# A change to a kernel

A Trainium2 kernel in raw Bass. Each change is traced through the code before it is run; then its result is given, and at the end why.

## The inputs

From the reference program:

~~~python
D_MODEL = 2048
BATCH = 1
SEQ = 256
DEPTH = 1
N_MEM = 256
MLA_HEADS = 16
QK_NOPE_DIM = 128
QK_ROPE_DIM = 64
V_HEAD_DIM = 128
KV_LORA_RANK = 512
QK_HEAD_DIM = QK_NOPE_DIM + QK_ROPE_DIM
SOFTMAX_SCALE = QK_HEAD_DIM ** -0.5
ROPE_THETA = 10000.0
Q_BLOCK = 128
LRU_WIDTH = D_MODEL
LRU_BLOCKS = 16
LRU_BLOCK_DIM = LRU_WIDTH // LRU_BLOCKS
LRU_CONV_WIDTH = 4
LRU_C = 8.0
X_HEADS = 4
X_HEAD_DIM = 128
D_FF = 5632
FFN_CONV_WIDTH = 3
EPS = 1e-6
Q_COLS = MLA_HEADS * QK_HEAD_DIM
IN_SIZES = (Q_COLS, KV_LORA_RANK, QK_ROPE_DIM, LRU_WIDTH, LRU_WIDTH, D_MODEL, D_MODEL)
IN_COLS = sum(IN_SIZES)
IN_SPLIT_IDX = tuple(int(v) for v in np.cumsum(IN_SIZES)[:-1])
kernel_name = "hybrid_mla_rglru_gated_merge_layer"
~~~

The reference program's inputs, by name, type and shape:

~~~text
x: float32 [1, 256, 2048]
mem: float32 [1, 256, 2048]
positions: int32 [1, 256]
g_pre_mix: float32 [1, 2048]
g_post_mix: float32 [1, 2048]
w_in: float32 [1, 2048, 11840]
g_ckv: float32 [1, 512]
w_ukv: float32 [1, 512, 4096]
w_o_mla: float32 [1, 2048, 2048]
w_conv_lru: float32 [1, 4, 2048]
b_conv_lru: float32 [1, 2048]
w_rg: float32 [1, 16, 128, 128]
b_rg: float32 [1, 16, 128]
w_ig: float32 [1, 16, 128, 128]
b_ig: float32 [1, 16, 128]
lru_lambda: float32 [1, 2048]
w_o_lru: float32 [1, 2048, 2048]
w_out: float32 [1, 2048, 2048]
g_pre_x: float32 [1, 2048]
g_post_x: float32 [1, 2048]
g_mem: float32 [1, 2048]
w_cq: float32 [1, 2048, 512]
w_ck: float32 [1, 2048, 512]
w_cv: float32 [1, 2048, 512]
w_co: float32 [1, 512, 2048]
g_pre_ffn: float32 [1, 2048]
g_post_ffn: float32 [1, 2048]
w_up: float32 [1, 2048, 11264]
w_fconv: float32 [1, 3, 11264]
b_fconv: float32 [1, 11264]
w_down: float32 [1, 5632, 2048]
~~~

## The kernel

This version passes the check below. Parts that the changes do not touch are left out, as marked.

~~~python
from contextlib import ExitStack
import concourse.bass as bass
from concourse import mybir
F32 = mybir.dt.float32
F32R = mybir.dt.float32r
I32 = mybir.dt.int32
ALU = mybir.AluOpType
ACT = mybir.ActivationFunctionType
AX = mybir.AxisListType.X
P = 128
D = 2048
T = 256
KT = D // P
# ... lines 14 to 21 left out
EPS = 1e-6
SLOTS = 4
LEAD = 2
OFF_CKV = HEADS * QH
OFF_LX = OFF_CKV + RANK + ROPE
OFF_LY = OFF_LX + D
OFF_GM = OFF_LY + D
OFF_GL = OFF_GM + D
X_GROUPS = [(0, 1), (1, 1), (2, 2), (4, 4), (8, 4), (12, 4)]
X_GROUP = [n for n, (_, count) in enumerate(X_GROUPS) for _ in range(count)]
CKV_BANKS = [3, 7]
# ... lines 33 to 39 stand in the diff
SCALE = QH ** -0.5
TERMS = [(0, 0), (1, 0), (0, 1)]
XSCALE = 128 ** -0.5
Q_ORDER = [1, 2, 0]
NEG = -1e30
G_PRE_MIX, G_POST_MIX, G_PRE_X, G_POST_X, G_MEM, G_PRE_FFN, G_POST_FFN, B_CONV = range(0, 128, 16)
W_CONV, B_RG, B_IG, LAM, G_CKV = 128, 192, 208, 224, 240
W_F, B_F = 256, 640
class Phase:
    def __init__(self, after, trips, ends, crosses=True):
# ... lines 50 to 54 left out
        self.used, self.done, g = [], [], 0
        for e in ends:
            self.done += [g + j + 1 for j in range(e)]
# ... lines 58 to 75 left out
class Tally:
    def __init__(self, eng, sem):
        self.eng, self.sem, self.n, self.off = eng, sem, 0, 0
    def mark(self, ins):
        ins.then_inc(self.sem, 1)
        self.n += 1
        return ins
    def now(self):
        return self.off + self.n
    def wait(self):
        self.eng.wait_ge(self.sem, self.now())
    def link(self, ins):
        self.mark(ins)
        self.wait()
# ... lines 90 to 108 left out
def build(nc, a, out):
# ... lines 110 to 120 left out
    with ExitStack() as ctx:
        def sb(name, shape, dt=F32):
            return ctx.enter_context(nc.sbuf_tensor(name, shape, dt))
        def sem(name):
            return ctx.enter_context(nc.semaphore(name))
        raw = sb("raw", [P, SLOTS, 2048])
        wsp = sb("wsp", [P, SLOTS, 2, 2048], F32R)
        hsp = sb("hsp", [P, KT, 2 * T], F32R)
        asp = sb("asp", [P, KT, 2 * T], F32R)
        big_a = sb("big_a", [P, KT, T])
        big_b = sb("big_b", [P, KT, T])
        scr = sb("scr", [P, 4096])
        cr = sb("cr", [P, 4, T])
        par = sb("par", [P, 6 * P])
        ident = sb("ident", [P, P])
        ones = sb("ones", [P, P])
        mask = sb("mask", [P, 3 * P])
        pos_i = sb("pos_i", [P, T], I32)
        invf = sb("invf", [P, 1])
        cur = sb("cur", [P, 512])
        st = sb("st", [P, 96])
        nst = sb("nst", [P, 4, 20])
        ps = ctx.enter_context(nc.psum_tensor("ps", [P, 8, 512], F32))
        def s(c, n=1):
            return scr[:, c * T:(c + n) * T]
        a_tok = big_a[:, :, :].rearrange("p (m k) t -> p m (k t)", m=2)
        b_tok = big_b[:, :, :].rearrange("p (m k) t -> p m (k t)", m=2)
        out_sb = raw[:, 0:2, :]
        x3_tok, y_tok = a_tok, b_tok
        g_row, sq_junk = raw[:, 2, :], raw[:, 3, :]
        yg = scr[:, :].rearrange("p (m d) -> p m d", m=2)
        ckv_tok = scr[:, 0:4 * T].rearrange("p (m d) -> p m d", m=2)
        ckv_junk = [s(8, 2), s(10, 2)]
        ckv_diag, x_diag = ([cur[:, n * P:(n + 1) * P] for n in at] for at in ((0, 1), (2, 3)))
# ... lines 155 to 171 left out
        junk, junk3 = ([scr[:, n * T:(n + 2) * T] for n in at] for at in ((0, 2), (12, 14)))
# ... lines 173 to 178 left out
        landed = [sem(f"landed{n}") for n in range(SLOTS)]
        hi_done, lo_done, gemm_step = sem("hi_done"), sem("lo_done"), sem("gemm_step")
        cross_done, tile_out = sem("cross_done"), sem("tile_out")
        dve_self, pool_self = sem("dve_self"), sem("pool_self")
        x_in = [sem(f"x_in{n}") for n in range(len(X_GROUPS))]
        x_rows_in = [sem(f"x_rows_in{m}") for m in range(2)]
        par_in, pos_in, gate_w_in, mem_in, x2_in = (
            sem(n) for n in ("par_in", "pos_in", "gate_w_in", "mem_in", "x2_in"))
        out_stored = sem("out_stored")
        consts_made, mask_made = sem("consts_made"), sem("mask_made")
        lam_exp, kv_cur = sem("lam_exp"), sem("kv_cur")
        g_in0, par_ready = sem("g_in0"), sem("par_ready")
        x_sq, x_hi, x_lo, x_diag_made, x_row_mm, x_row_out = (
            sem(n) for n in ("x_sq", "x_hi", "x_lo", "x_diag_made", "x_row_mm", "x_row_out"))
        first_in = [sem(f"first_in{c}") for c in range(2)]
        first_hi, first_lo = sem("first_hi"), sem("first_lo")
        h_scaled, h_hi, h_lo = sem("h_scaled"), sem("h_hi"), sem("h_lo")
        ckv_mm, ckv_sq, ckv_out, ckv_scaled, ckv_turned, ckv_hi, ckv_lo = (
            sem(n) for n in ("ckv_mm", "ckv_sq", "ckv_out", "ckv_scaled", "ckv_turned", "ckv_hi", "ckv_lo"))
        var_ready, root_ready = sem("var_ready"), sem("root_ready")
        angle_ready, table_ready = sem("angle_ready"), sem("table_ready")
        rot_done, roped = sem("rot_done"), sem("roped")
        scores_done, neg_max, exps_done, sums_inv, probs_ready, probs_turned, probs_copied, pv_done, o_hi, o_lo = (
            sem(n) for n in ("scores_done", "neg_max", "exps_done", "sums_inv", "probs_ready", "probs_turned",
                             "probs_copied", "pv_done", "o_hi", "o_lo"))
        conv_done, gates_mm, gates_act, lru_t, lru_root, lru_a, lru_scan, y_act, hrg, hrg_hi, hrg_lo = (
            sem(n) for n in ("conv_done", "gates_mm", "gates_act", "lru_t", "lru_root", "lru_a", "lru_scan",
                             "y_act", "hrg", "hrg_hi", "hrg_lo"))
        lru_rc = sem("lru_rc")
        merged_out, m_turned, m_hi, m_lo = sem("merged_out"), sem("m_turned"), sem("m_hi"), sem("m_lo")
        mem_sq, mem_cols_in, mem_hi, mem_lo, mem_diag_made, mem_row_mm, mem_row_out = (
            sem(n) for n in ("mem_sq", "mem_cols_in", "mem_hi", "mem_lo", "mem_diag_made", "mem_row_mm", "mem_row_out"))
        rms_ready = sem("rms_ready")
        g_mix_in, wo_mm, wo_sq, wo_gain = (sem(n) for n in ("g_mix_in", "wo_mm", "wo_sq", "wo_gain"))
# ... lines 213 to 219 stand in the diff
        dn_done, y_out, g_in = sem("dn_done"), sem("y_out"), sem("g_in")
        fin_sq, fin_out = sem("fin_sq"), sem("fin_out")
        def wo_ready(eng, n):
            if n % 4 == 3:
                eng.wait_ge(gemm_step, PH_WO.g0 + 8 * (n // 4 + 1))
            else:
                eng.wait_ge(wo_mm, 3 * (n // 4) + n % 4 + 1)
        def co_ready(eng, n):
# ... lines 228 to 231 left out
        def wo_cols(n):
            return n // 2 % 2, slice((n // 4) * 1024 + (n % 2) * 512, (n // 4) * 1024 + (n % 2 + 1) * 512)
        def quarter(b):
            return slice(b * 512, (b + 1) * 512)
# ... lines 236 to 239 left out
        def load_rows(eng, m):
            eng.dma_start(a_tok[:, m, :], x_tok[:, m, :]).then_inc(x_rows_in[m], 16)
# ... lines 242 to 244 left out
        def xst(h, n):
            at = 64 + 8 * h + 2 * n
            return st[:, at:at + 2]
        def col(base, m):
            return par[:, bass.ds(m + base, 1)]
        def piece_size(ph, i, c):
            if ph is PH_A:
                return 2 * (RANK + ROPE) if c < ph.n else 8 * QH
            if ph is PH_Q0 and c < ph.n:
                return 8 * QH
            last = isinstance(i, int) and i == ph.trips - 1
            if (ph is PH_Q and not (last and c >= ph.n)) or (ph is PH_UKV and last and c >= ph.n):
# ... lines 257 to 271 left out
        def _(sp):
            def piece(ph, i, c, k, cols, src):
# ... lines 274 to 276 left out
                dst = raw[:, slot, 0:k * cols].rearrange("p (k c) -> p k c", k=k)
# ... lines 278 to 345 left out
            for c in range(4):
                piece(PH_CO, 0, c, 1, D, w_co[:, c:c + 1, :])
# ... lines 348 to 357 left out
            sp.dma_start(g_row, a["g_post_ffn"].to_broadcast([P, D])).then_inc(g_in, 16)
            for m in range(2):
                for b in range(4):
                    sp.wait_ge(fin_out, 4 * m + b + 1)
                    cols = slice(b * 512, (b + 1) * 512)
                    sp.dma_start(out_tok[:, m, cols], out_sb[:, m, cols]).then_inc(out_stored, 16)
            sp.wait_ge(out_stored, 128)
        @block.tensor
        def _(pe):
# ... lines 367 to 445 left out
            def turn(src_tok, k, bank, col, done):
                for m in range(2):
                    mm = pe.transpose(ps[:, bank, col + m * P:col + (m + 1) * P], src_tok[:, m, k * P:(k + 1) * P], ident[:, :])
                mm.then_inc(done, 1)
# ... lines 450 to 491 left out
            def turn_ckv():
# ... lines 493 to 495 left out
                for j in range(RT):
                    for m in range(2):
                        at = (j % 2) * T + m * P
# ... lines 499 to 583 left out
            for i in range(PH_OM.trips):
                for c in range(8):
                    token_piece(PH_OM, i, c, asp, [0, 1, 2, 3])
# ... lines 587 to 609 left out
            def turn_merged(ks):
                for k in ks:
# ... lines 612 to 615 left out
                    turn(a_tok, k, 4 + k // 2 % 4, (k % 2) * T, m_turned)
            def o_lru(i):
                last = isinstance(i, int) and i == PH_OL.trips - 1
                for c in range(8):
                    if c == 4:
                        pe.wait_ge(hrg_lo, KT)
                    token_piece(PH_OL, i, c, hsp if c < 4 else asp, [0, 1, 2, 3])
# ... lines 623 to 628 left out
            for p in range(16):
# ... lines 630 to 633 left out
                for m, k in [(m, k) for m in range(2) for k in pair] if p == 0 else [(m, k) for k in pair for m in range(2)]:
                    if p == 0 and k == 0:
                        pe.wait_ge(tile_out, PH_OL.t_end - 2 + 2 * m)
                    for b in range(2):
                        at = (k % 2) * 1024 + b * 512
                        mm = rows_mm(4 * (p // 8) + 2 * m + b, hsp, k, m, p % 4, slice(at, at + 512), k == 0, k == KT - 1)
# ... lines 640 to 644 left out
            def turn_x2(c):
                for k in X2_TURNS[c]:
# ... lines 647 to 650 left out
                    turn(a_tok, k, 4 + k // 2 % 4, (k % 2) * T, x2_turned)
# ... lines 652 to 654 left out
            for u in range(2):
                wide_unit(PH_CK, 0, u, asp, between=turn_x2)
# ... lines 657 to 665 left out
            def x_turn(h):
                pe.wait_ge(probs_ready, 32 + 2 * (h + 1))
                for m in range(2):
                    for q in range(2):
                        mm = pe.transpose(ps[:, 4 + h, m * T + q * P:m * T + (q + 1) * P],
                                          XP[h][:, q, m * P:(m + 1) * P], ident[:, :])
# ... lines 672 to 680 left out
            for c in range(4):
                arrive(PH_CV, 0, c)
                u, h = c // 2, c % 2
                for m in range(2):
# ... lines 685 to 689 left out
                    for k in range(8):
                        f, l = h == 0 and k == 0, h == 1 and k == 7
                        token_tile(PH_CV, 2 * u + m, m, lambda _, two, k=k: rhs(k, two), 8 * h + k, 1, asp, f, l,
# ... lines 693 to 702 left out
            def co(c, m, bs=range(4)):
                arrive(PH_CO, 0, c)
                pe.wait_ge(o_lo, HEADS // 2 + (XH if m else c + 1))
                for b in bs:
                    if (c, m) == (0, 0) and b % 2 == 0:
                        pe.wait_ge(tile_out, PH_CV.t_end - 2 + b)
                    mm = rows_mm(4 * m + b, hsp, c, m, c, quarter(b), c == 0, c == 3)
                    if c == 3 and (m, b) != (1, 3):
                        mm.then_inc(co_mm, 1)
                if m and bs[-1] == 3:
# ... lines 713 to 726 stand in the diff
                for _ in range(count):
                    pe.matmul(ps[:, 1, 0:P], ident[:, :], ident[:, :], start=True, stop=True)
            co(0, 0)
            x_pv(2)
            x_pv(3)
            co(1, 0)
            co(0, 1)
            co(1, 1)
            for m in range(2):
                for b in range(4):
                    for c in (2, 3):
                        co(c, m, [b])
# ... lines 739 to 752 stand in the diff
                        pe.wait_ge(x3_lo, k + 1)
                    def rr_sum():
                        pe.wait_ge(diag_made, 2)
                        for m in range(2):
                            mm = pe.matmul(ps[:, 4, m * P:(m + 1) * P], ones[:, :], diag[m], start=True, stop=True)
                        mm.then_inc(rr_mm, 1)
                    wide_unit(up, i, 0, asp, ready=x3_ready if first else None)
                    wide_piece(up, i, 2, asp)
                    if first:
                        rr_sum()
                    wide_piece(up, i, 3, asp)
# ... lines 764 to 769 left out
                def dn_mm(c, k, m, b, first, last):
                    return rows_mm(4 * m + b, hsp, k, m, c, quarter(b), first, last)
# ... lines 772 to 804 left out
        def _(act):
            act.dma_start(par[:, 0:KT], a["tables"][:, 0:KT]).then_inc(g_in0, 16)
            load_half(act, 0, 0)
            def root(n, out_, in_, scale=1.0):
                act.wait_ge(var_ready, n)
                act.activation(out_, in_, ACT.Sqrt, scale=scale).then_inc(root_ready, 1)
            def hi(ph, i, c):
# ... lines 812 to 816 left out
                elif not isinstance(i, int) or ph.g(i, 0) > 0:
# ... lines 818 to 820 left out
                act.activation(wsp[:, p0 % SLOTS, 0, 0:n], raw[:, p0 % SLOTS, 0:n], ACT.Copy).then_inc(hi_done, 1)
            def cross(ph, i, j, slot=None, bank=None, scaled=None, scale=1.0):
                slot = j % 4 if slot is None else slot
                bank = j % 4 if bank is None else bank
                act.wait_ge(gemm_step, ph.g(i, ph.done[j]))
                if not isinstance(i, int) or ph.t(i, j) >= 3:
                    act.wait_ge(tile_out, ph.t(i, j) - 2)
                if scaled is not None:
                    act.wait_ge(up_ready, scaled)
                act.activation(cr[:, slot, :], ps[:, bank, T:2 * T], ACT.Copy, scale=scale).then_inc(cross_done, 1)
            def gate(ph, i, j, bank, dst, scale=1.0):
                act.wait_ge(gemm_step, ph.g(i, ph.done[j]))
                act.wait_ge(tile_out, ph.t(i, j))
                act.activation(dst, ps[:, bank, :], ACT.Sigmoid, scale=scale).then_inc(tile_out, 1)
            act.wait_ge(consts_made, 1)
            act.activation(st[:, 95:96], ones[:, 0:1], ACT.Sqrt)
            def x_high(ks):
                for k in ks:
                    act.wait_ge(x_in[X_GROUP[k]], 16)
                    act.activation(hsp[:, k, 0:T], big_b[:, k, :], ACT.Copy, scale=par[:, G_PRE_MIX + k:G_PRE_MIX + k + 1]).then_inc(x_hi, 1)
            def x_square(m):
                act.wait_ge(x_rows_in[m], 16)
                act.activation(a_tok[:, m, :], a_tok[:, m, :], ACT.Square, accum_out=nst[:, 3, 8 + m:9 + m]).then_inc(x_sq, 1)
            def half_high(c, k):
                act.wait_ge(landed[c] if k else first_in[c], 16)
                cols = slice(k * half, (k + 1) * half)
                act.activation(wsp[:, c, 0, cols], raw[:, c, cols], ACT.Copy).then_inc(hi_done if k else first_hi, 1)
# ... lines 848 to 861 left out
            root(1, nst[:, 3, 10:12], nst[:, 3, 8:10])
            cross(PH_A, 0, 0, slot=3, bank=4)
            for m in range(2):
# ... lines 865 to 868 left out
                act.activation(ckv_junk[m], ps[:, CKV_BANKS[m], :], ACT.Square, accum_out=nst[:, 2, 8 + m:9 + m]).then_inc(ckv_sq, 1)
            hi(PH_Q0, 0, 2)
            root(2, nst[:, 2, 10:12], nst[:, 2, 8:10])
            def half_turn(src):
                for at in (0, 64):
                    for to, frm in ((at, at + 32), (at + 32, at)):
                        act.activation(ROTT[to:to + 32, :], src[frm:frm + 32, :], ACT.Copy).then_inc(rot_done, 1)
            hi(PH_Q0, 0, 3)
            act.wait_ge(par_in, 16)
            for j in range(RT):
                act.wait_ge(ckv_turned, j - j % 2 + 2)
                act.activation(asp[:, j, 0:T], ps[:, 5 + j // 2, (j % 2) * T:(j % 2 + 1) * T], ACT.Copy,
                               scale=par[:, G_CKV + j:G_CKV + j + 1]).then_inc(ckv_hi, 1)
# ... lines 882 to 898 left out
            def attention(u, ph, i, between):
# ... lines 900 to 913 left out
                for e in range(2):
                    act.wait_ge(probs_turned, u * 2 + e + 1)
                    act.activation(PT[e], ps[:, 5 + 2 * e, 0:384], ACT.Copy).then_inc(probs_copied, 1)
# ... lines 917 to 919 left out
                act.activation(asp[:, bass.ds(u * 2, 2), 0:T], ps[:, 6, :].rearrange("p (e t) -> p e t", e=2),
                               ACT.Copy).then_inc(o_hi, 1)
# ... lines 922 to 926 left out
            def gm_gates(i, half):
                for m in range(2):
                    gate(PH_GM, i, 2 * half + m, [1, 2, 0, 3][2 * half + m], a_tok[:, m, quarter(2 * i + half)],
                         scale=nst[:, 3, 14 + m:15 + m])
            act.wait_ge(par_ready, 2)
            act.activation(st[:, 48:64], st[:, 32:48], ACT.Exp, scale=-1.0).then_inc(lam_exp, 1)
            attention(HEADS // 2 - 1, PH_GM, 0, lambda part: part and gm_gates(0, 0))
            for m in range(2):
                act.dma_start(b_tok[:, m, :], mem_tok[:, m, :]).then_inc(mem_in, 16)
# ... lines 936 to 944 left out
            for i in range(PH_OM.trips):
                for c in range(8):
                    hi(PH_OM, i, c + LEAD)
                    if i == 0 and c < 2:
                        act.wait_ge(mem_in, 32)
                        act.activation(scr[:, 2048:4096], b_tok[:, c, :], ACT.Square, accum_out=st[:, c:c + 1]).then_inc(mem_sq, 1)
# ... lines 951 to 955 left out
                    if (i, c) in H_PAIRS:
                        n = H_PAIRS.index((i, c))
                        act.wait_ge(h_scaled, n + 1)
                        act.activation(hsp[:, 2 * n:2 * n + 2, 0:T], HT[n % 2], ACT.Copy).then_inc(h_hi, 1)
# ... lines 960 to 963 left out
            def y_hi(i):
                for e in range(2):
                    act.wait_ge(hrg, i * 2 + e + 1)
                    act.activation(asp[:, bass.ds(i * 2 + e, 1), 0:T].rearrange("p a t -> p (a t)"), YY[e],
                                   ACT.Copy).then_inc(hrg_hi, 1)
            def lru(i):
# ... lines 970 to 979 left out
                for e in range(2):
                    act.wait_ge(gates_mm, i * 2 + e + 1)
                    for g, (buf, b) in enumerate(((RG, B_RG), (IG, B_IG))):
                        act.activation(buf[e], ps[:, 4 + e, g * T:(g + 1) * T], ACT.Sigmoid,
                                       bias=par[:, bass.ds(i * 2 + b + e, 1)]).then_inc(gates_act, 1)
                for e in range(2):
                    act.wait_ge(gates_act, i * 4 + 2 * e + 2)
                    act.activation(TH[e], RG[e], ACT.Tanh, scale=par[:, bass.ds(i * 2 + LAM + e, 1)]).then_inc(lru_t, 1)
                for e in range(2):
                    act.wait_ge(lru_t, i * 2 + e + 1)
                    act.activation(SQT[e], TH[e], ACT.Sqrt, scale=4.0).then_inc(lru_root, 1)
# ... lines 991 to 998 left out
            def merged_hi(ks):
                for k in ks:
                    act.wait_ge(m_turned, k - k % 2 + 2)
                    act.activation(hsp[:, k, 0:T], ps[:, 4 + k // 2 % 4, (k % 2) * T:(k % 2 + 1) * T], ACT.Copy).then_inc(m_hi, 1)
            def o_lru(i):
                first, last = (isinstance(i, int) and i == n for n in (0, PH_OL.trips - 1))
                for c in range(8):
                    hi(PH_OL, i, c + LEAD)
                    if first and c == 0:
                        y_hi(PH_LRU.trips - 1)
                        act.dma_start(g_res, a["g_post_mix"].to_broadcast([P, D])).then_inc(g_mix_in, 16)
# ... lines 1010 to 1019 left out
            def mem_high(ks):
                for k in ks:
                    act.activation(asp[:, k, 0:T], big_b[:, k, :], ACT.Copy, scale=par[:, G_MEM + k:G_MEM + k + 1]).then_inc(mem_hi, 1)
            def square(out_, in_, norm, m, b):
                return act.activation(out_, in_, ACT.Square, accum_out=nst[:, norm, 4 * m + b:4 * m + b + 1])
# ... lines 1025 to 1031 left out
            def root2(n, norm, ms):
                root(n, nst[:, norm, 10 + ms.start:10 + ms.stop], nst[:, norm, 8 + ms.start:8 + ms.stop])
            for p in range(16):
# ... lines 1035 to 1043 left out
                if p == 4:
                    act.wait_ge(m_lo, KT)
                    act.dma_start(a_tok, x_tok).then_inc(x2_in, 16)
                if p == 8:
                    wo_square(range(4))
            def x2_high(ks):
                for k in ks:
                    act.wait_ge(x2_turned, k - k % 2 + 2)
                    act.activation(hsp[:, k, 0:T], ps[:, 4 + (k // 2) % 4, (k % 2) * T:(k % 2 + 1) * T], ACT.Copy,
                                   scale=par[:, G_PRE_X + k:G_PRE_X + k + 1]).then_inc(x2_hi, 1)
            def x2_square(ns):
                for n in ns:
# ... lines 1056 to 1059 left out
                    square(junk[n % 2], a_tok[:, m, quarter(b)], 1, m, b).then_inc(x2_sq, 1)
            for c in range(4):
                hi(PH_CK, 0, c + LEAD)
                if c == 0:
                    wo_square(range(4, 8))
                    root2(4, 0, slice(0, 2))
                    act.wait_ge(wo_gain, 8)
                    act.dma_start(g_res, a["g_post_x"].to_broadcast([P, D])).then_inc(g_x_in, 16)
# ... lines 1068 to 1071 left out
            for c in range(4):
# ... lines 1073 to 1082 left out
                if c == 2:
                    root2(5, 1, slice(0, 2))
            def x_exps(h):
                act.wait_ge(neg_max, HEADS + h + 1)
                for q in range(2):
                    act.activation(XP[h][:, q, :], ps[:, 4 + h, q * T:(q + 1) * T], ACT.Exp,
                                   bias=xst(h, 1)[:, q:q + 1], scale=nst[:, 1, 16 + q:17 + q], accum_out=xst(h, 2)[:, q:q + 1]).then_inc(exps_done, 1)
            def x_copy(h):
                act.wait_ge(probs_turned, HEADS + h + 1)
                act.activation(XP[h], ps[:, 4 + h, :].rearrange("p (m t) -> p m t", m=2), ACT.Copy).then_inc(probs_copied, 1)
            def co_hi(h):
                act.wait_ge(pv_done, HEADS // 2 + h + 1)
                act.activation(hsp[:, h, 0:T], ps[:, 4 + h, 0:T], ACT.Copy).then_inc(o_hi, 1)
            for c in range(4):
                hi(PH_CV, 0, c + LEAD)
                if c == 1:
                    for h in range(XH):
                        x_exps(h)
                    for e in range(2):
                        cross(PH_CV, 0, e, scale=st[:, 26 + e:27 + e])
                if c == 2:
                    for h in range(XH):
                        x_copy(h)
            for h in range(2):
                co_hi(h)
            for e in range(2):
                cross(PH_CV, 0, 2 + e, scale=st[:, 26 + e:27 + e])
            hi(PH_CO, 0, 2)
            for h in range(2, XH):
                co_hi(h)
# ... lines 1113 to 1120 stand in the diff
                if m:
                    act.wait_ge(x3_sq, 1)
                else:
                    act.wait_ge(co_gain, 8)
                act.activation(x3_junk, a_tok[:, m, :], ACT.Square, accum_out=nst[:, 3, 8 + m:9 + m]).then_inc(x3_sq, 1)
            hi(PH_CO, 0, 4)
            hi(PH_CO, 0, 5)
            for m in range(2):
                for b in range(4):
                    co_ready(act, 4 * m + b)
# ... lines 1131 to 1137 stand in the diff
            x3_square(0)
            hi(PH_UP[0], 0, 3)
            x3_square(1)
            for n, ((f0, fn), up, dn) in enumerate(zip(GROUPS, PH_UP, PH_DN)):
                def up_round(i, first=False):
                    def bias(v):
                        for e in range(2):
                            act.wait_ge(up_ready, i * 4 + 2 * f0 + 2 * v + e + 1)
                            m = i * 2 + f0 + e + v * FT
                            act.activation(UC[2 * v + e], UR[2 * v + e], ACT.Identity, scale=col(W_F + 2 * P, m),
                                           bias=col(B_F, m)).then_inc(up_bias, 1)
# ... lines 1149 to 1155 left out
                    if first:
                        root2(8, 3, slice(0, 2))
                        hi(up, i, 4)
                        hi(up, i, 5)
                    bias(0)
# ... lines 1161 to 1168 left out
                    bias(1)
                    for e in range(2):
                        act.wait_ge(hid_out, i * 2 + f0 + e + 1)
                        act.activation(hsp[:, bass.ds(i * 2 + e, 1), 0:T].rearrange("p a t -> p (a t)"), HID[e],
                                       ACT.Copy).then_inc(hid_hi, 1)
# ... lines 1174 to 1191 left out
        def _(dve):
# ... lines 1193 to 1201 left out
            def add(ph, i, j, dst, slot=None, bank=None):
                slot = j % 4 if slot is None else slot
                bank = j % 4 if bank is None else bank
                dve.wait_ge(cross_done, ph.x(i, j) + 1)
                return dve.tensor_tensor(dst, ps[:, bank, 0:T], cr[:, slot, :], ALU.add)
            def tile_at(buf, m):
                return buf[:, bass.ds(m, 1), :].rearrange("p a t -> p (a t)")
            def small_rms(n, src_sem, count):
                dve.wait_ge(src_sem, count)
                dve.tensor_scalar(st[:, 2:4], st[:, 0:2], 1.0 / D, EPS, ALU.mult, ALU.add).then_inc(var_ready, 1)
                dve.wait_ge(root_ready, n)
                newton(st[:, 2:4], st[:, 4:6], st[:, 6:8], st[:, 26:28])
            def newton(v, root_, r0, r):
                own.link(dve.reciprocal(r0, root_))
                own.link(dve.tensor_tensor(r, r0, r0, ALU.mult))
                own.link(dve.tensor_tensor(r, r, v, ALU.mult))
                own.link(dve.tensor_scalar(r, r, -0.5, 1.5, ALU.mult, ALU.add))
                ins = dve.tensor_tensor(r, r, r0, ALU.mult)
# ... lines 1220 to 1223 left out
            def tok_rms(n, norm, ms, sq_sem, count):
                v, root_, r0, r = (nst[:, norm, at + ms.start:at + ms.stop] for at in (8, 10, 12, 14))
                dve.wait_ge(sq_sem, count)
                own.link(dve.tensor_reduce(v, nst[:, norm, 0:8].rearrange("p (m b) -> p m b", m=2)[:, ms, :], AX, ALU.add))
                dve.tensor_scalar(v, v, 1.0 / D, EPS, ALU.mult, ALU.add).then_inc(var_ready, 1)
                dve.wait_ge(root_ready, n)
# ... lines 1230 to 1235 left out
            def half_low(c, k):
                dve.wait_ge(hi_done if k else first_hi, c + 1)
                cols = slice(k * half, (k + 1) * half)
                dve.tensor_tensor(wsp[:, c, 1, cols], raw[:, c, cols], wsp[:, c, 0, cols].bitcast(F32),
# ... lines 1240 to 1242 left out
            own.link(dve.tensor_scalar(hsp[:, 0, 0:T], big_b[:, 0, :], par[:, G_PRE_MIX:G_PRE_MIX + 1], None, ALU.mult))
# ... lines 1244 to 1252 left out
            for c in range(8):
# ... lines 1254 to 1256 left out
                if c == 2:
                    dve.wait_ge(pos_in, 32)
                    own.link(dve.tensor_copy(COS, pos_i[:, :]))
                    own.link(dve.tensor_scalar(COS, COS, invf[:, 0:1], None, ALU.mult))
                    own.link(dve.tensor_scalar(SIN, COS, 1.0 / (2 * PI), MAGIC, ALU.mult, ALU.add))
                    own.link(dve.tensor_scalar(SIN, SIN, -MAGIC, None, ALU.add))
                if c == 3:
                    for part in TWO_PI:
                        own.link(dve.scalar_tensor_tensor(out=COS, in0=SIN, scalar=-part, in1=COS, op0=ALU.mult, op1=ALU.add))
# ... lines 1266 to 1271 left out
            dve.tensor_scalar(v, v, 1.0 / D, EPS, ALU.mult, ALU.add).then_inc(var_ready, 1)
            dve.wait_ge(root_ready, 1)
            newton(v, nst[:, 3, 10:12], nst[:, 3, 12:14], r)
            for m in range(2):
                dve.tensor_scalar(x_diag[m], ident[:, :], nst[:, 3, 14 + m:15 + m], None, ALU.mult).then_inc(x_diag_made, 1)
# ... lines 1277 to 1281 left out
            own.wait()
# ... lines 1283 to 1287 left out
            dve.tensor_scalar(v, v, 1.0 / RANK, EPS, ALU.mult, ALU.add).then_inc(var_ready, 1)
# ... lines 1289 to 1295 left out
            dve.wait_ge(root_ready, 2)
            newton(v, nst[:, 2, 10:12], nst[:, 2, 12:14], nst[:, 2, 14:16])
            for m in range(2):
                dve.tensor_scalar(ckv_diag[m], ident[:, :], nst[:, 2, 14 + m:15 + m], nst[:, 3, 14 + m:15 + m], ALU.mult, ALU.mult).then_inc(ckv_scaled, 1)
# ... lines 1300 to 1314 left out
            def q_out(ph, i):
# ... lines 1316 to 1318 left out
                for n, b in enumerate(Q_ORDER):
                    dve.wait_ge(cross_done, ph.x(i, n) + 1)
                    if b == 0:
                        ins = dve.tensor_tensor(QN[0], ps[:, b, 0:T], cr[:, n, :], ALU.add)
                    else:
                        for src, dst, to in moves[b]:
                            ins = dve.tensor_tensor(dst[to, :], ps[src, b, 0:T], cr[src, n, :], ALU.add)
                    ins.then_inc(tile_out, 1)
            q_out(PH_Q0, 0)
            def ukv(i):
                for c in range(4):
                    if (i, c) != (0, 0):
                        lo(PH_UKV, i, c + LEAD)
                    for j in range(2):
                        add(PH_UKV, i, 4 * c + j, bank=3 + j, dst=tile_at(big_a, i * 8 + 2 * c + j)).then_inc(tile_out, 1)
                    if (i, c) == (0, 0):
                        lo(PH_UKV, i, c + LEAD)
                    for m in range(2):
                        add(PH_UKV, i, 4 * c + 2 + m, bank=5 + m, dst=b_tok[:, m, bass.ds(i * 1024 + c * T, T)]).then_inc(tile_out, 1)
# ... lines 1338 to 1347 left out
            def attention(u, ph, i, between, per=0):
# ... lines 1349 to 1352 left out
                for e in range(2):
                    dve.wait_ge(scores_done, u * 2 + e + 1)
                    for q in range(2):
                        cols = slice(P * q, P * q + P * (q + 1))
                        own.mark(dve.scalar_tensor_tensor(out=PR[e][:, cols], in0=ps[:, 3 + e, cols], scalar=nst[:, 3, 16 + q:17 + q],
                                                          in1=mask[:, cols], op0=ALU.mult, op1=ALU.add))
                    own.wait()
# ... lines 1360 to 1371 left out
                dve.tensor_tensor(asp[:, bass.ds(u * 2, 2), T:2 * T], ps[:, 6, :].rearrange("p (e t) -> p e t", e=2),
                                  asp[:, bass.ds(u * 2, 2), 0:T].bitcast(F32), ALU.subtract).then_inc(o_lo, 1)
# ... lines 1374 to 1382 left out
            e_, s_, s2, p_ = st[:, 48:64], st[:, 32:48], st[:, 64:80], st[:, 80:96]
# ... lines 1384 to 1397 left out
            def gated(i, half):
                for m in range(2):
                    j = 2 * half + m
                    dve.wait_ge(gemm_step, PH_OM.g(i, PH_OM.done[j]))
# ... lines 1402 to 1408 left out
            for i in range(PH_OM.trips):
                for c in range(8):
                    n = H_PAIRS.index((i, c)) if (i, c) in H_PAIRS else None
                    if n is not None:
# ... lines 1413 to 1415 left out
                        own.wait()
# ... lines 1417 to 1420 left out
                    if i == 0 and c == 2:
                        small_rms(3, mem_sq, 2)
                        for m in range(2):
                            dve.tensor_scalar(diag[m], ident[:, :], st[:, 26 + m:27 + m], None, ALU.mult).then_inc(mem_diag_made, 1)
# ... lines 1425 to 1430 left out
            def lru(i):
# ... lines 1432 to 1441 left out
                for d in (1, 2, 3):
                    for e in range(2):
                        dve.wait_ge(dve_self, own.now() - 1 + (e if d == 3 else 0))
                        ins = dve.scalar_tensor_tensor(out=XC[e][:, d:T], in0=XR[e][:, 0:T - d],
# ... lines 1446 to 1479 left out
            def o_lru(i):
# ... lines 1481 to 1489 left out
                for m in range(2):
                    dve.wait_ge(gemm_step, PH_OL.g(i, PH_OL.done[2 + m]))
                    dve.wait_ge(tile_out, PH_OL.t(i, 2 + m))
                    dve.tensor_tensor(OLG[m], OLG[m], ps[:, 2 + m, :], ALU.mult).then_inc(tile_out, 1)
                for m in range(2):
                    dve.wait_ge(tile_out, PH_OL.t(i, 2 + m) + 1)
                    g = a_tok[:, m, bass.ds(i * 512, 512)]
                    dve.tensor_tensor(g, g, OLG[m], ALU.add).then_inc(merged_out, 1)
            rounds(dve, PH_OL, o_lru, first_apart=True, last_apart=True)
            def mem_low(ks):
                for k in ks:
                    dve.wait_ge(mem_hi, k + 1)
                    dve.scalar_tensor_tensor(out=asp[:, k, T:2 * T], in0=big_b[:, k, :],
                                             scalar=par[:, G_MEM + k:G_MEM + k + 1], in1=asp[:, k, 0:T].bitcast(F32),
                                             op0=ALU.mult, op1=ALU.subtract).then_inc(mem_lo, 1)
            def wo_gains(ns):
                for n in ns:
                    dve.wait_ge(wo_sq, n + 1)
                    m, cols = wo_cols(n)
                    dve.tensor_tensor(b_tok[:, m, cols], ps[:, n, :], g_res[:, cols], ALU.mult).then_inc(wo_gain, 1)
            def make_diag(norm, m):
                dve.tensor_scalar(diag[m], ident[:, :], nst[:, norm, 14 + m:15 + m], None, ALU.mult).then_inc(diag_made, 1)
# ... lines 1512 to 1523 left out
            def x2_add(b):
                for m in range(2):
                    x = a_tok[:, m, quarter(b)]
                    dve.scalar_tensor_tensor(out=x, in0=b_tok[:, m, quarter(b)], scalar=nst[:, 0, 14 + m:15 + m], in1=x,
# ... lines 1528 to 1534 left out
            for c in range(4):
                lo(PH_CK, 0, c + LEAD)
                if c == 0:
                    wo_gains(range(4, 8))
                    tok_rms(4, 0, slice(0, 2), wo_sq, 8)
# ... lines 1540 to 1545 left out
                if c % 2:
                    for e in range(2):
                        own.mark(add(PH_CK, 0, c - 1 + e, CKT[c - 1 + e]))
                    own.wait()
# ... lines 1550 to 1554 left out
            for c in range(4):
# ... lines 1556 to 1561 left out
                if c == 2:
                    tok_rms(5, 1, slice(0, 2), x2_sq, 8)
                    dve.tensor_scalar(nst[:, 1, 16:18], nst[:, 1, 14:16], XSCALE, None, ALU.mult).then_inc(x2_scale, 1)
                    dve.tensor_scalar(nst[:, 1, 18:20], nst[:, 1, 14:16], -XSCALE, None, ALU.mult).then_inc(x2_scale, 1)
            def x_max(h):
                dve.wait_ge(scores_done, HEADS + h + 1)
                own.link(dve.tensor_reduce(xst(h, 0), ps[:, 4 + h, :].rearrange("p (q t) -> p q t", q=2), AX, ALU.max))
                dve.wait_ge(x2_scale, 2)
                dve.tensor_tensor(xst(h, 1), xst(h, 0), nst[:, 1, 18:20], ALU.mult).then_inc(neg_max, 1)
            def x_norm(h):
                dve.wait_ge(exps_done, 2 * HEADS + 2 * h + 2)
                own.link(dve.reciprocal(xst(h, 3), xst(h, 2)))
# ... lines 1574 to 1597 left out
                v_rows(2 + e, CVT[:, e, T:2 * T])
            lo(PH_CO, 0, 2)
            for h in range(2, XH):
                co_lo(h)
            lo(PH_CO, 0, 3)
            def co_gains(m, bs):
                for b in bs:
                    dve.wait_ge(co_sq, 4 * m + b + 1)
                    dve.tensor_tensor(b_tok[:, m, quarter(b)], ps[:, 4 * m + b, :], g_res[:, quarter(b)],
# ... lines 1607 to 1628 stand in the diff
                dve.scalar_tensor_tensor(out=r, in0=r, scalar=1.5, in1=r0, op0=ALU.add, op1=ALU.mult).then_inc(rms_ready, 1)
                rms_n[0] += 1
                dve.wait_ge(rms_ready, rms_n[0])
            lo(PH_CO, 0, 4)
            lo(PH_CO, 0, 5)
            dve.wait_ge(g_x_in, 16)
            co_gains(0, range(3))
# ... lines 1636 to 1651 stand in the diff
            for n, ((f0, fn), up, dn) in enumerate(zip(GROUPS, PH_UP, PH_DN)):
                n0 = own.n
                def up_round(i, first=False):
                    def sums(v):
                        for j in (2 * v, 2 * v + 1):
                            add(up, i, j, cr[:, j, :]).then_inc(tile_out, 1)
                    def unit(v):
                        for e in range(2):
                            dve.wait_ge(tile_out, up.t(i, 2 * v + e) + 1)
                            dve.tensor_tensor(UR[2 * v + e], cr[:, 2 * v + e, :], RR, ALU.mult).then_inc(up_ready, 1)
                        for e in range(2):
# ... lines 1663 to 1665 left out
                            own.mark(dve.scalar_tensor_tensor(out=buf[:, 1:T], in0=src[:, 0:T - 1], scalar=col(W_F + P, m),
# ... lines 1667 to 1675 left out
                    if first:
                        v = nst[:, 3, 8:10]
                        dve.wait_ge(x3_sq, 2)
                        dve.tensor_scalar(v, v, 1.0 / D, EPS, ALU.mult, ALU.add).then_inc(var_ready, 1)
                    sums(0)
                    if first:
                        dve.wait_ge(root_ready, 8)
                        newton(v, nst[:, 3, 10:12], nst[:, 3, 12:14], nst[:, 3, 14:16])
# ... lines 1684 to 1686 left out
                        dve.wait_ge(rr_mm, 1)
                        own.link(dve.tensor_copy(RR, ps[:, 4, 0:T]))
# ... lines 1689 to 1732 left out
            def gain(m, b):
                cols = slice(b * 512, (b + 1) * 512)
                dve.wait_ge(y_out, 8 * (len(GROUPS) - 1) + 4 * m + b + 1)
                own.mark(dve.tensor_tensor(yg[:, m, cols], y_tok[:, m, cols], g_row[:, cols], ALU.mult))
            def fin_rms(m):
                v, root_, r0, r = (st[:, at + m:at + m + 1] for at in (2, 4, 6, 26))
                dve.wait_ge(fin_sq, 4 * m + 4)
                own.link(dve.tensor_reduce(st[:, 48 + m:49 + m], st[:, 40 + 4 * m:44 + 4 * m], AX, ALU.add))
                dve.tensor_scalar(v, st[:, 48 + m:49 + m], 1.0 / D, EPS, ALU.mult, ALU.add).then_inc(var_ready, 1)
                dve.wait_ge(root_ready, 9 + m)
                newton(v, root_, r0, r)
            def fin(m, b):
                cols = slice(b * 512, (b + 1) * 512)
                dve.scalar_tensor_tensor(out=out_sb[:, m, cols], in0=yg[:, m, cols], scalar=st[:, 26 + m:27 + m],
                                         in1=x3_tok[:, m, cols], op0=ALU.mult, op1=ALU.add).then_inc(fin_out, 1)
# ... lines 1748 to 1754 left out
            own.wait()
            for b in range(4):
                dn_y(1, b)
                fin(0, b)
                gain(1, b)
            fin_rms(1)
            own.wait()
            for b in range(4):
                fin(1, b)
        @block.gpsimd
        def _(pool):
            own = Tally(pool, pool_self)
            own.mark(pool.memset(ident[:, :], 0.0))
            pool.memset(ones[:, :], 1.0).then_inc(consts_made, 1)
            own.wait()
            pool.affine_select(out=ident[:, :], in_=ident[:, :], compare_op=ALU.not_equal, fill=1.0, base=0,
                               pattern=[[-1, P]], channel_multiplier=1).then_inc(consts_made, 1)
            own.link(pool.memset(mask[:, :], 0.0))
            for q in range(2):
                blk = mask[:, 2 * q * P:(2 * q + 1) * P]
                ins = pool.affine_select(out=blk, in_=blk, compare_op=ALU.is_ge, fill=NEG, base=0, pattern=[[-1, P]],
                                         channel_multiplier=1)
                ins.then_inc(mask_made, 1)
            def attention(u):
# ... lines 1779 to 1781 left out
                pool.tensor_copy(scr[:, 768:1280].rearrange("p (m d) -> p m d", m=2), b_tok[:, :, bass.ds(u * T, T)]).then_inc(kv_cur, 1)
# ... lines 1783 to 1799 left out
            def lru(i):
# ... lines 1801 to 1803 left out
                for e in range(2):
                    pool.wait_ge(gates_act, i * 4 + 2 * e + 2)
                    own.mark(pool.tensor_tensor(IG[e], IG[e], XC[e], ALU.mult))
                    pool.wait_ge(lru_root, i * 2 + e + 1)
                    pool.wait_ge(lru_rc, i * 2 + e + 1)
                    own.mark(pool.tensor_tensor(SQT[e], SQT[e], RC[e], ALU.mult))
                    own.link(pool.tensor_scalar(RC[e], RC[e], 2.0, -1.0, ALU.mult, ALU.add))
# ... lines 1811 to 1815 left out
            for (f0, fn), up in zip(GROUPS, PH_UP):
                def up_round(i):
                    for e in range(2):
                        done = i * 2 + f0 + e
                        pool.wait_ge(gelu_done, done + 1)
# ... lines 1821 to 1829 left out
def kernel(**inputs):
# ... lines 1831 to 1838 left out
    for at, name in TABLES:
        cols = np.asarray(inputs[name][0]).reshape(-1, P).T
        tables[:, at:at + cols.shape[1]] = cols
# ... lines 1842 to 1844 left out
    for name in ("x", "mem"):
        cols = np.asarray(inputs[name][0]).T.reshape(KT, P, T).transpose(1, 0, 2)
        arrays[name + "_cols"] = np.ascontiguousarray(cols).reshape(P, KT * T)
# ... lines 1848 to 1850 left out
    out = nc.dram_tensor("out", (1, T, D), F32, kind="ExternalOutput").ap()
# ... lines 1852 to 1854 left out
~~~

## The check

Each version is built for the chip and then run in the instruction-level simulator with its race detector on. The run must end, and the outputs must be finite and agree with the reference within bounds. A version can fail by a data race, a semaphore race, a deadlock, NaN or inf, wrong values, a read of memory that it has not written, or a refusal by the build. The simulator fills memory that was never written with NaN and refuses most reads of bytes that still belong to an earlier tile.

## Change 1, to the kernel above

~~~diff
--- before.py
+++ after.py
@@ -33,7 +33,7 @@
 H_PAIRS = [(0, 1), (0, 6), (1, 0), (1, 1), (1, 2), (1, 4), (1, 5), (1, 6)]
 X2_TURNS = [range(0), range(8), range(0), range(8, 16)]
 X2_EVICTS = [range(0), range(0), range(8), range(0)]
-X3_BANKS = [2, 3, 4, 5, 6, 7, 2, 3]
+X3_AT = [(2, 0), (3, 0)] + [(b, n) for b in (4, 5, 6, 7, 2, 3, 4) for n in range(2)]
 TWO_PI = (6.28125, 0.0019350051879882812, 3.019916050561733e-07)
 MAGIC = 12582912.0
 PI = 3.141592653589793
@@ -213,7 +213,8 @@
         x2_out, x2_sq, x2_scale, x2_turned, x2_hi, x2_lo = (
             sem(n) for n in ("x2_out", "x2_sq", "x2_scale", "x2_turned", "x2_hi", "x2_lo"))
         g_x_in, co_mm, co_sq, co_gain, diag_made = (sem(n) for n in ("g_x_in", "co_mm", "co_sq", "co_gain", "diag_made"))
-        x3_turned, x3_hi, x3_lo, x3_sq, rr_mm = (sem(n) for n in ("x3_turned", "x3_hi", "x3_lo", "x3_sq", "rr_mm"))
+        x3_turned, x3_hi, x3_lo, x3_sq, x3_half, rr_mm = (
+            sem(n) for n in ("x3_turned", "x3_hi", "x3_lo", "x3_sq", "x3_half", "rr_mm"))
         x3_out = [sem(f"x3_out{m}") for m in range(2)]
         up_ready, up_bias, up_conv, gelu_done, hid_out, hid_hi, hid_lo = (
             sem(n) for n in ("up_ready", "up_bias", "up_conv", "gelu_done", "hid_out", "hid_hi", "hid_lo"))
@@ -713,14 +714,15 @@
                     mm.then_inc(gemm_step, 1)
             def turn_x3(m, ks):
                 for k in ks:
-                    if k % 4 == 0:
+                    if m == 1 and k == 0:
+                        pe.wait_ge(x3_half, 1)
+                    elif k % 4 == 0 or (m, k) == (1, 2):
                         pe.wait_ge(x3_out[m], k // 4 + 1)
-                    if 4 <= k < 12 and k % 2 == 0:
-                        pe.wait_ge(co_gain, 3 + k // 2)
-                    if k == 12:
-                        pe.wait_ge(x3_lo, 4)
-                    at = (k % 2) * T + m * P
-                    mm = pe.transpose(ps[:, X3_BANKS[k // 2], at:at + P], a_tok[:, m, k * P:(k + 1) * P], ident[:, :])
+                    if 2 <= k < 10 and k % 2 == 0:
+                        pe.wait_ge(co_gain, 4 + k // 2)
+                    bank, n = X3_AT[k]
+                    at = n * T + m * P
+                    mm = pe.transpose(ps[:, bank, at:at + P], a_tok[:, m, k * P:(k + 1) * P], ident[:, :])
                     if m:
                         mm.then_inc(x3_turned, 1)
             def keep_warm(count):
@@ -739,14 +741,16 @@
             turn_x3(0, range(4))
             keep_warm(2)
             turn_x3(0, range(4, 8))
-            keep_warm(4)
-            turn_x3(1, range(8))
+            keep_warm(3)
+            turn_x3(1, range(4))
             for n, ((f0, fn), up, dn) in enumerate(zip(GROUPS, PH_UP, PH_DN)):
                 enter(up, [0, 1, 2, 3])
                 if n:
                     pe.wait_ge(y_out, 8 * n - 4)
                 def up_round(i, first=False):
                     def x3_ready(k):
+                        if k == 2:
+                            turn_x3(1, range(4, 8))
                         if k in (3, 7):
                             for m in range(2):
                                 turn_x3(m, range(k + 5, k + 9))
@@ -1113,8 +1117,9 @@
             hi(PH_CO, 0, 3)
             def x3_high(ks):
                 for k in ks:
-                    act.wait_ge(x3_turned, k - k % 2 + 2)
-                    act.activation(asp[:, k, 0:T], ps[:, X3_BANKS[k // 2], (k % 2) * T:(k % 2 + 1) * T], ACT.Copy,
+                    act.wait_ge(x3_turned, k + 1 if k < 2 else k - k % 2 + 2)
+                    b, n = X3_AT[k]
+                    act.activation(asp[:, k, 0:T], ps[:, b, n * T:(n + 1) * T], ACT.Copy,
                                    scale=par[:, G_PRE_FFN + k:G_PRE_FFN + k + 1]).then_inc(x3_hi, 1)
             def x3_square(m):
                 act.wait_ge(x3_out[m], 4)
@@ -1131,7 +1136,11 @@
                     if 4 * m + b >= 2:
                         act.wait_ge(co_sq, 4 * m + b - 1)
                     square(junk3[b % 2], ps[:, 4 * m + b, :], 2, m, b).then_inc(co_sq, 1)
-                root2(6 + m, 2, slice(m, m + 1))
+                if m == 0:
+                    root2(6, 2, slice(0, 1))
+            act.wait_ge(co_sq, 8)
+            act.wait_ge(var_ready, 7)
+            act.activation(nst[:, 2, 11:12], nst[:, 2, 7:8], ACT.Sqrt, scale=1.0 / D, bias=nst[:, 2, 9:10]).then_inc(root_ready, 1)
             x3_high(range(12))
             hi(PH_UP[0], 0, 2)
             x3_high(range(12, KT))
@@ -1607,22 +1616,32 @@
                                       ALU.mult).then_inc(co_gain, 1)
             def x3_low(ks):
                 for k in ks:
-                    dve.wait_ge(x3_hi, k - k % 2 + 2)
-                    dve.scalar_tensor_tensor(out=asp[:, k, T:2 * T], in0=ps[:, X3_BANKS[k // 2], (k % 2) * T:(k % 2 + 1) * T],
+                    dve.wait_ge(x3_hi, k + 1 if k < 2 else k - k % 2 + 2)
+                    b, n = X3_AT[k]
+                    dve.scalar_tensor_tensor(out=asp[:, k, T:2 * T], in0=ps[:, b, n * T:(n + 1) * T],
                                              scalar=par[:, G_PRE_FFN + k:G_PRE_FFN + k + 1], in1=asp[:, k, 0:T].bitcast(F32),
                                              op0=ALU.mult, op1=ALU.subtract).then_inc(x3_lo, 1)
-            def x3_add(m, b):
-                x = a_tok[:, m, quarter(b)]
-                dve.scalar_tensor_tensor(out=x, in0=b_tok[:, m, quarter(b)], scalar=nst[:, 2, 14 + m:15 + m], in1=x,
-                                         op0=ALU.mult, op1=ALU.add).then_inc(x3_out[m], 1)
+            def x3_add(m, b, cols=None, done=None):
+                cols = quarter(b) if cols is None else cols
+                x = a_tok[:, m, cols]
+                dve.scalar_tensor_tensor(out=x, in0=b_tok[:, m, cols], scalar=nst[:, 2, 14 + m:15 + m], in1=x,
+                                         op0=ALU.mult, op1=ALU.add).then_inc(x3_out[m] if done is None else done, 1)
             def co_norm(m):
                 v, root_, r0, r, vh, s_ = (nst[:, 2, at + m:at + m + 1] for at in (8, 10, 12, 14, 16, 18))
-                dve.wait_ge(co_sq, 4 * m + 4)
-                own.link(dve.tensor_reduce(s_, nst[:, 2, 4 * m:4 * m + 4], AX, ALU.add))
-                dve.tensor_scalar(v, s_, 1.0 / D, EPS, ALU.mult, ALU.add).then_inc(var_ready, 1)
-                own.mark(dve.tensor_scalar(vh, s_, -0.5 / D, -0.5 * EPS, ALU.mult, ALU.add))
                 if m == 0:
+                    dve.wait_ge(co_sq, 4)
+                    own.link(dve.tensor_reduce(s_, nst[:, 2, 0:4], AX, ALU.add))
+                    dve.tensor_scalar(v, s_, 1.0 / D, EPS, ALU.mult, ALU.add).then_inc(var_ready, 1)
+                    own.mark(dve.tensor_scalar(vh, s_, -0.5 / D, -0.5 * EPS, ALU.mult, ALU.add))
                     co_gains(0, [3])
+                else:
+                    dve.wait_ge(co_sq, 7)
+                    own.link(dve.tensor_reduce(s_, nst[:, 2, 4:7], AX, ALU.add))
+                    dve.tensor_scalar(v, s_, 1.0 / D, EPS, ALU.mult, ALU.add).then_inc(var_ready, 1)
+                    own.link(dve.tensor_scalar(vh, s_, -0.5 / D, -0.5 * EPS, ALU.mult, ALU.add))
+                    dve.wait_ge(co_sq, 8)
+                    own.mark(dve.scalar_tensor_tensor(out=vh, in0=nst[:, 2, 7:8], scalar=-0.5 / D, in1=vh, op0=ALU.mult, op1=ALU.add))
+                    own.wait()
                 dve.wait_ge(root_ready, 6 + m)
                 own.link(dve.reciprocal(r0, root_))
                 own.link(dve.scalar_tensor_tensor(out=r, in0=r0, scalar=vh, in1=r0, op0=ALU.mult, op1=ALU.mult))
@@ -1636,16 +1655,20 @@
             co_norm(0)
             x3_add(0, 0)
             x3_add(0, 1)
-            co_gains(1, range(3))
+            co_gains(1, range(2))
             co_norm(1)
-            x3_add(1, 0)
+            x3_add(1, 0, slice(0, T), x3_half)
+            x3_add(1, 0, slice(T, 2 * T))
+            x3_low(range(2))
             x3_add(1, 1)
-            co_gains(1, [3])
-            x3_low(range(4))
+            x3_low(range(2, 4))
             x3_add(0, 2)
+            co_gains(1, [2])
+            dve.wait_ge(co_gain, 7)
             x3_add(1, 2)
             x3_low(range(4, 8))
             x3_add(0, 3)
+            co_gains(1, [3])
             dve.wait_ge(co_gain, 8)
             x3_add(1, 3)
             x3_low(range(8, KT))
~~~

### Trace

1. The diff in order.
   - `X3_BANKS` becomes `X3_AT`, a list of (bank, half) for k = 0..15.
   - New semaphore `x3_half`.
   - PE `turn_x3`: new waits on `x3_half`, `x3_out`, `co_gain`; banks from `X3_AT`; the `x3_lo` wait is gone.
   - PE calls: `keep_warm(3)`, `turn_x3(1, range(4))`, and `turn_x3(1, range(4, 8))` moved into `x3_ready(2)`.
   - ACT `x3_high`: wait count for k < 2 and bank lookup.
   - ACT root 7: a direct Sqrt with scale 1/D and bias `nst[:, 2, 9:10]`.
   - DVE `x3_low`, `x3_add` (optional columns and semaphore), `co_norm` split by m.
   - DVE order of `co_gains`, `x3_add` and `x3_low`.

2. `X3_AT` by hand: k=0 (2,0), k=1 (3,0), k=2,3 bank 4, k=4,5 bank 5, k=6,7 bank 6, k=8,9 bank 7, k=10,11 bank 2, k=12,13 bank 3, k=14,15 bank 4. That is 2 + 14 = 16 entries. Each entry holds T = 256 columns at offset 0 or 256, so the 512-column bank is not exceeded.

3. `x3_half`. `x3_add(1, 0, slice(0, T), x3_half)` raises it to 1 after columns 0:256, which are k = 0 and 1. The other half raises `x3_out[1]` to 1, `x3_add(1, 1)` to 2, `x3_add(1, 2)` to 3, `x3_add(1, 3)` to 4. PE waits `x3_half` >= 1 at (1,0), `x3_out[1]` >= 1 at (1,2), >= 2 at (1,4). Does the square of row m=1 see the first half? It waits `x3_out[1]` >= 4, and ACT has already waited `x3_turned` >= 1, which follows PE's wait on `x3_half`. Ordered.

4. Root 7 on ACT. The partial sum covers `nst[:, 2, 4:7]` after `co_sq` >= 7; v = s/D + EPS goes to column 9 and raises `var_ready` to 7. ACT waits `co_sq` >= 8 and `var_ready` >= 7, then takes sqrt(nst7/D + v), the full variance. DVE adds nst7 × (-0.5/D) to `vh` after `co_sq` >= 8, linked before and waited after. The Trainium skill's ScalarE page gives func(scale·in + bias) with a [128,1] pointer bias, so the operand is legal and the value is right. Do the waits close a cycle? `co_sq` 8 needs ACT to square bank 7, with `co_sq` >= 6, ACT's own earlier count, as its only printed semaphore wait besides the matmul's readiness. `var_ready` 7 needs `co_sq` 7, not 8. No cycle here.

5. Banks against `co_gain`. The co results sit in bank 4m+b. DVE gains: `co_gains(0, range(3))` brings `co_gain` to 3; `co_norm(0)` does `co_gains(0, [3])`, bringing 4; `co_gains(1, range(2))` brings 5 and 6 (banks 4 and 5). Then `co_gains(1, [2])` brings 7 (bank 6) and `co_gains(1, [3])` brings 8 (bank 7). PE waits `4 + k // 2` for even k in 2..8: k=2 waits 5 for bank 4, k=4 waits 6 for bank 5, k=6 waits 7 for bank 6, k=8 waits 8 for bank 7. Each bank is guarded by the gain that last reads it. Banks 2 and 3 at k = 0, 1 are guarded by `x3_out[0]` >= 1, which DVE issues after gain 4. No collision follows from this map.

6. Can each of those waits be reached? PE runs, in order: `turn_x3(0, range(4))`, `keep_warm(2)`, `turn_x3(0, range(4, 8))`, `keep_warm(3)`, `turn_x3(1, range(4))`. In the first call k=0 needs `x3_out[0]` >= 1 and k=2 needs `co_gain` >= 5; both are met. In the second, k=4 needs `x3_out[0]` >= 2 and `co_gain` >= 6; both are met. At k=6 PE stops on `co_gain` >= 7.

7. Who raises `co_gain` to 7? DVE's printed order after gain 6 is `co_norm(1)`, whose m=1 branch has no gain; `x3_add(1, 0, slice(0, T), x3_half)`; the second half; `x3_low(range(2))`; `x3_add(1, 1)`; `x3_low(range(2, 4))`; `x3_add(0, 2)`; and only then `co_gains(1, [2])`. So `x3_low(0)` must get through first. It executes `dve.wait_ge(x3_hi, 1)`.

8. Who raises `x3_hi`? Only ACT's `x3_high`, which for k=0 executes `act.wait_ge(x3_turned, 1)`. `x3_turned` is incremented in `turn_x3` under `if m:`, so only by row m=1. The first such transpose is in `turn_x3(1, range(4))`, which stands behind the k=6 wait of `turn_x3(0, range(4, 8))` in PE's program. The m=0 transposes raise nothing.

9. The cycle is therefore: PE at (m=0, k=6) waits `co_gain` 7; DVE, which would raise it, waits `x3_hi` 1; ACT waits `x3_turned` 1; PE would raise that only after the k=6 wait. Does the old code show the same shape? There k=6 waited `3 + 3 = 6`, and DVE did `co_gains(1, range(3))`, reaching 7, before any `x3_low`. The new code both raised the k=6 demand to 7 and moved gain 7 behind `x3_low(range(4))`. Could PE's queue pass the wait? The Trainium skill's TensorE page allows only weight loads to be pulled ahead of matmuls; matmuls stay in program order, and the later transpose is issued behind a queue wait in any case.

10. Remaining places. `x3_ready(2)` calls `turn_x3(1, range(4, 8))`, and later turns need `x3_out[m]` 3 and 4 and `co_gain` 8; none is reached. Reuse of banks 2, 3 and 4 for k = 10..15 without the removed `x3_lo` wait relies on the surrounding `x3_lo` waits, at k = 3 and 7 in the `x3_ready` loop; it too lies past the stop.

11. Weighing: no earlier race or illegal operand appears in the printed changes. The three-engine cycle depends on no timing, since every count is fixed by program order. The forecast is that PE, ACT and DVE stop for ever after `co_gain` reaches 6.

Verdict before the run: it deadlocks (chance of passing: 3 in 100).

### Result

The version deadlocked.

~~~text
DeadlockException: Deadlock detected!
simulate(): machine quiescent with 49 timeline(s) still parked — deadlock:
  core 0 I-10579: parked on SemWait { wait: SyncWait { sync_type: semaphore, id: 217, ant_name: Some("gelu_done"), wait_mode: sem_ge_imm, wait_value: Some(1), wait_reg: None }, receive_overhead_ns: 8 }
  core 0 I-10703: parked on SemWait { wait: SyncWait { sync_type: semaphore, id: 105, ant_name: Some("lo_done"), wait_mode: sem_ge_reg, wait_value: None, wait_reg: Some("SP_tmp_426") }, receive_overhead_ns: 0 }
  core 0 I-4522: parked on SemWait { wait: SyncWait { sync_type: semaphore, id: 204, ant_name: Some("co_gain"), wait_mode: sem_ge_imm, wait_value: Some(7), wait_reg: None }, receive_overhead_ns: 29 }
  core 0 I-7596: parked on SemWait { wait: SyncWait { sync_type: semaphore, id: 206, ant_name: Some("x3_turned"), wait_mode: sem_ge_imm, wait_value: Some(1), wait_reg: None }, receive_overhead_ns: 8 }
[cut]
~~~

## Trying a fix

Step 9 found it: the message parks one wait on `co_gain` 7 and one on `x3_turned` 1; the rest is cut. A repair must put `turn_x3(1, range(4))` ahead of the k = 6 turn, keeping the late gain and early rows.

~~~diff
--- before.py
+++ after.py
@@ -741,5 +741,5 @@
             turn_x3(0, range(4))
             keep_warm(2)
-            turn_x3(0, range(4, 8))
+            turn_x3(0, range(4, 6))
             keep_warm(3)
             turn_x3(1, range(4))
@@ -751,4 +751,5 @@
                     def x3_ready(k):
                         if k == 2:
+                            turn_x3(0, range(6, 8))
                             turn_x3(1, range(4, 8))
                         if k in (3, 7):
~~~

Before the row 1 turns PE now needs only `co_gain` 6. Those turns release `x3_low(range(4))` and then gain 7, which `x3_ready(2)` awaits. Both row 0 turns of bank 6 still precede `x3_turned` 8. Gain 8 follows `x3_low(range(4, 8))`, whose turns precede the k = 8 wait. Bank reuse at k = 10 to 15 follows `x3_lo` counts 3 and 7. Left-out lines of `enter` and `wide_unit`, or a hidden race, remain the risk. Chance of passing: 87 in 100.

The patched version passed the check.

The run confirms that the cycle is gone and nothing behind it fails the check; it was not run on a chip. The patch cures the fault. It gives up the k = 6 and 7 turns of row 0 before the first up-projection matmuls. "needs only `co_gain` 6" omits `x3_out[0]` 2, which DVE raises before gain 5. "the rest is cut" is not exact: the printed part also parks waits on `gelu_done` 1 and `lo_done`. DVE's wait on `x3_hi` 1 is not in the printed part and is read from the code.

## Why change 1 failed

The deciding rule comes from the code: an increment must not stand behind a wait that depends on it. The kernel before the change was protected by `co_gains(1, range(3))`, which stood before every `x3_low`, and by the lower demand at k = 6. A chip would hang too: the Trainium skill's page on debugging hangs names an unsatisfiable set of semaphore waits as a cause (not run on a chip).

The trace in hindsight. The forecast was right. Steps 6 to 8 decided it.

Step 10 is false where it says reuse relies on waits "at k = 3 and 7". In `x3_ready` the turns come before `pe.wait_ge(x3_lo, k + 1)`, so the preceding waits are those of k=2 and k=6, values 3 and 7. Banks 2, 3 and 4 need 1, 2 and 4, so the conclusion stands, provided `wide_unit`, left out, calls `ready` in order of k.

The deadlock left step 4's root arithmetic and step 10's bank reuse open. The patched version keeps both and passed the check, which bears them out in the simulator.

To carry over. When a change raises a wait count on one engine and moves the matching increment later on another, list what that increment now stands behind and follow each such wait back to see whether it needs the first engine to pass.
